# A change to a kernel

A Trainium2 kernel in Tile. Each change is traced through the code before it is run; then its result is given, and at the end why.

## The inputs

From the reference program:

~~~python
D_MODEL = 1024
BATCH = 1
SEQ = 1024
DEPTH = 1
MIX_WIDTH = D_MODEL
ATT_WIDTH = MIX_WIDTH // 2
GMLP_WIDTH = MIX_WIDTH - ATT_WIDTH
ATT_HEAD_DIM = 64
N_ATT_HEADS = ATT_WIDTH // ATT_HEAD_DIM
N_GMLP_GROUPS = 8
GMLP_GROUP_DIM = GMLP_WIDTH // N_GMLP_GROUPS
CHUNK = 128
Q_BLOCK = 128
D_FF = 2816
CONV_WIDTH = 3
EPS = 1e-6
Q_END = ATT_WIDTH
K_END = 2 * ATT_WIDTH
V_END = 3 * ATT_WIDTH
U_END = V_END + GMLP_WIDTH
G_END = U_END + GMLP_WIDTH
IN_COLS = G_END + N_ATT_HEADS
kernel_name = "fox_gmlp_convffn_hybrid"
_drawn_inputs = setup_inputs
def setup_inputs(seed: int = 0) -> dict:
    key = jax.random.key(seed)
    ks = jax.random.split(key, 16)
    f32 = jnp.float32
    x = jax.random.normal(ks[0], (BATCH, SEQ, D_MODEL), f32)
    norm_mix_g = 1.0 + 0.02 * jax.random.normal(ks[1], (DEPTH, D_MODEL), f32)
    w_in = jax.random.normal(ks[2], (DEPTH, D_MODEL, IN_COLS), f32) * D_MODEL ** -0.5
    b_forget = 2.0 + 0.5 * jax.random.normal(ks[3], (DEPTH, N_ATT_HEADS), f32)
    gmlp_norm_g = 1.0 + 0.02 * jax.random.normal(ks[4], (DEPTH, GMLP_WIDTH), f32)
    w_spatial = jax.random.normal(ks[5], (DEPTH, N_GMLP_GROUPS, CHUNK, CHUNK), f32) * CHUNK ** -0.5
    b_spatial = 1.0 + 0.1 * jax.random.normal(ks[6], (DEPTH, N_GMLP_GROUPS, CHUNK), f32)
    w_out = jax.random.normal(ks[7], (DEPTH, MIX_WIDTH, D_MODEL), f32) * MIX_WIDTH ** -0.5
    norm_ffn_g = 1.0 + 0.02 * jax.random.normal(ks[8], (DEPTH, D_MODEL), f32)
    w_up = jax.random.normal(ks[9], (DEPTH, D_MODEL, 2 * D_FF), f32) * D_MODEL ** -0.5
    conv_w = jax.random.normal(ks[10], (DEPTH, CONV_WIDTH, 2 * D_FF), f32) * CONV_WIDTH ** -0.5
    conv_b = 0.01 * jax.random.normal(ks[11], (DEPTH, 2 * D_FF), f32)
    w_down = jax.random.normal(ks[12], (DEPTH, D_FF, D_MODEL), f32) * D_FF ** -0.5
    norm_final_g = 1.0 + 0.02 * jax.random.normal(ks[13], (D_MODEL,), f32)
    return {"x": x, "norm_mix_g": norm_mix_g, "w_in": w_in, "b_forget": b_forget,
            "gmlp_norm_g": gmlp_norm_g, "w_spatial": w_spatial, "b_spatial": b_spatial,
            "w_out": w_out, "norm_ffn_g": norm_ffn_g, "w_up": w_up, "conv_w": conv_w,
            "conv_b": conv_b, "w_down": w_down, "norm_final_g": norm_final_g}
def setup_inputs(seed=0):
    import zlib
    import numpy as np
    out = dict(_drawn_inputs(seed))
    spreads = {}
    factors = {'norm_mix_g': 3.543,
     'gmlp_norm_g': 8.0,
     'norm_ffn_g': 4.552,
     'conv_b': 22.153,
     'norm_final_g': 7.537}
    for name, (base, spread) in spreads.items():
        noise = np.random.default_rng([zlib.crc32(name.encode()), seed]).standard_normal(out[name].shape)
        drawn = base * np.exp(spread * noise) if base else spread * noise
        out[name] = __import__('jax').numpy.asarray(drawn.astype(out[name].dtype))
    for name, factor in factors.items():
        out[name] = (out[name] * factor).astype(out[name].dtype)
    return out
~~~

## The kernel

This version passes the check below. Parts that the changes do not touch are left out, as marked.

~~~python
from contextlib import ExitStack
import concourse.bass as bass
import concourse.tile as tile
from concourse import mybir
from concourse.masks import make_identity
from concourse._compat import with_exitstack
F32 = mybir.dt.float32
F32R = mybir.dt.float32r
BF16 = mybir.dt.bfloat16
AF = mybir.ActivationFunctionType
ALU = mybir.AluOpType
AX = mybir.AxisListType
P = 128
EPS = 1e-6
BIG = 3.0e38
# ... lines 16 to 32 stand in the diff
    ps1 = ExitStack()
    psa = ps1.enter_context(tc.tile_pool(name="psa", bufs=4, space=bass.MemoryType.PSUM))
    uid = [0]
    def nm(s):
        uid[0] += 1
# ... lines 38 to 45 stand in the diff
        return psa.tile([P, 512], F32, tag=FTAG, bufs=FB, name=nm("pf"))
    def sbank():
        return psa.tile([P, 512], F32, tag="s", name=nm("ps"))
    def f32(ap):
        return ap.bitcast(F32)
# ... lines 51 to 58 stand in the diff
    lim = cst.tile([P, 1], F32, name="lim")
    dve.memset(eps, EPS)
    dve.memset(one, 1.0)
    dve.memset(lim, BIG)
    ident = cst.tile([P, P], F32, name="ident")
    make_identity(nc, ident)
    identb = cst.tile([P, P], BF16, name="identb")
    dve.tensor_copy(identb, ident)
    maskb = cst.tile([P, P], BF16, name="maskb")
# ... lines 68 to 75 stand in the diff
    ncq = cst.tile([P, 8, 8], F32, name="ncq")
    qd = drm.tile([8, 2, 64, 1024], F32, name="qd")
# ... lines 78 to 84 stand in the diff
        if len(XTAG[k]) == 1:
            t = sb(XTAG[k][0], [P, 2, 1024], F32R)
            return t[:, 0, :], t[:, 1, :]
        return tuple(sb(g, [P, 1024], F32R) for g in XTAG[k])
    X = [None] * 8
    def load_x(k):
        xr = sb("raw", [P, 1024])
        X[k] = xtile(k)
        parts = [(0, 512), (512, 1024)] if k == 0 else [(0, 1024)]
        for a, b in parts:
            sp.dma_start(out=xr[:, a:b], in_=xT[k * P:(k + 1) * P, a:b])
        for a, b in parts:
            act.activation(X[k][0][:, a:b], xr[:, a:b], AF.Copy, scale=g1[:, k:k + 1])
            dve.scalar_tensor_tensor(out=X[k][1][:, a:b], in0=xr[:, a:b], scalar=g1[:, k:k + 1],
                                     in1=f32(X[k][0][:, a:b]), op0=ALU.mult, op1=ALU.subtract)
    def split_w(src, hl, hi_eng="act", lo_eng="dve"):
        h, l = hl
        if hi_eng == "act":
            act.copy(h, src)
        elif hi_eng == "pool":
            pool.tensor_copy(h, src)
        else:
            dve.tensor_copy(h, src)
        eng = dve if lo_eng == "dve" else pool
        eng.tensor_tensor(out=l, in0=src, in1=f32(h), op=ALU.subtract)
    def tm_block(bi, first, evac):
        banks = ([bank() for _ in range(BB)] + ([fbank()] if FTAG == 'f' else [])
                 + [sbank() for _ in range(4)])
        for kk in range(4):
            if first:
                load_x(2 * kk)
            wr = sb("raw", [P, 2, 512])
            whl = sb("whl", [P, 2, 2, 512], F32R)
            if first and kk == 0:
                for j in range(2):
                    sp.dma_start(out=wr[:, j, :], in_=wtm[bi, kk, :, j, :])
                    split_w(wr[:, j, :], (whl[:, 0, j, :], whl[:, 1, j, :]))
            else:
                sp.dma_start(out=wr, in_=wtm[bi, kk])
                split_w(wr, (whl[:, 0], whl[:, 1]))
            if first:
                load_x(2 * kk + 1)
            for j in range(2):
                k = 2 * kk + j
                for tt in range(8):
                    xs = slice(tt * P, (tt + 1) * P)
                    pe.matmul(banks[tt], X[k][0][:, xs], whl[:, 0, j, :], start=(k == 0), stop=False)
                    pe.matmul(banks[tt], X[k][0][:, xs], whl[:, 1, j, :], start=False, stop=False)
                    pe.matmul(banks[tt], X[k][1][:, xs], whl[:, 0, j, :], start=False, stop=(k == 7))
        for tt in range(8):
            evac(tt, banks[tt])
    def rstd_pass():
        for c in range(4):
            xa = sb("A", [P, 2, 1024])
            sp.dma_start(out=xa, in_=xtok[2 * c * P:(2 * c + 2) * P, :].rearrange("(j p) d -> p j d", p=P))
            for j in range(2):
                tt = 2 * c + j
                act.activation(xa[:, j, :], xa[:, j, :], AF.Square, accum_out=ss1[:, tt:tt + 1])
        act.activation(rstd1, ss1, AF.Sqrt, bias=eps[:, 0:1], scale=1.0 / 1024)
        dve.reciprocal(rstd1, rstd1)
    vgt = []
    def evac_vg(tt, ps):
        if tt % 4 == 0:
            vgt.append(sb("G", [P, 4, 512]))
        act.activation(vgt[tt // 4][:, tt % 4, :], ps, AF.Gelu_apprx_tanh, scale=rstd1[:, tt:tt + 1])
    ut = []
    def evac_u(tt, ps):
        if tt % 4 == 0:
            ut.append(sb("A", [P, 4, 512]))
        act.activation(ut[tt // 4][:, tt % 4, :], ps, AF.Gelu_apprx_tanh, scale=rstd1[:, tt:tt + 1])
    V = []
    def evac_v(tt, ps):
        if tt % 2 == 0:
            V.append(sb("V", [P, 2, 8, 2, 64], F32R))
        v = V[tt // 2]
        p3 = ps.rearrange("p (h d) -> p h d", h=8)
        act.activation(v[:, tt % 2, :, 0, :], p3, AF.Copy, scale=rstd1[:, tt:tt + 1])
        dve.scalar_tensor_tensor(out=v[:, tt % 2, :, 1, :], in0=p3, scalar=rstd1[:, tt:tt + 1],
                                 in1=f32(v[:, tt % 2, :, 0, :]), op0=ALU.mult, op1=ALU.subtract)
    pend = []
    tm_block(0, True, lambda tt, ps: pend.append((tt, ps)))
    rstd_pass()
    for tt, ps in pend:
        evac_vg(tt, ps)
    vgs = [None] * 4
    def gate_norm():
        gms = cst.tile([P, 64], F32, name="gms")
        gg = sb("raw", [P, 512])
        sp.dma_start(out=gg, in_=ggain.to_broadcast((P, 512)))
        for hf in range(2):
            sq = sb("G", [P, 4, 512])
            pool.tensor_tensor(out=sq, in0=vgt[hf], in1=vgt[hf], op=ALU.mult)
            dve.tensor_reduce(out=gms[:, hf * 32:(hf + 1) * 32],
                              in_=sq.rearrange("p t (g d) -> p (t g) d", d=64), axis=AX.X, op=ALU.add)
        act.activation(gms, gms, AF.Sqrt, bias=eps[:, 0:1], scale=1.0 / 64)
        dve.reciprocal(gms, gms)
        for c in range(4):
            vgs[c] = sb("H", [P, 2, 2, 8, 64], F32R)
        for hf in range(2):
            v3 = vgt[hf].rearrange("p t (g d) -> p (t g) d", d=64)
            dve.tensor_tensor(out=v3, in0=v3,
                              in1=gms[:, hf * 32:(hf + 1) * 32].unsqueeze(2).to_broadcast((P, 32, 64)),
# ... lines 187 to 189 left out
            for c in range(4):
                src = vgt[hf][:, :, c * P:(c + 1) * P].rearrange("p t (g d) -> p g t d", g=2)
                h = vgs[c][:, 0, :, hf * 4:hf * 4 + 4, :]
                l = vgs[c][:, 1, :, hf * 4:hf * 4 + 4, :]
                act.copy(h, src)
                dve.tensor_tensor(out=l, in0=src, in1=f32(h), op=ALU.subtract)
    gate_norm()
    tm_block(1, False, evac_u)
    rb = sb("G", [P, 1024])
    pst = bank()
    pe.transpose(pst[0:8, 0:P], rstd1, ident)
    rbt = sb("raw", [8, P])
    dve.tensor_copy(rbt, pst[0:8, 0:P])
    sp.dma_start(out=rbd, in_=rbt)
    sp.dma_start(out=rb, in_=rbd.rearrange("a b -> (a b)").unsqueeze(0).to_broadcast((P, 1024)))
    tm_block(2, False, evac_v)
    def forget():
        wf_sb = sb("raw", [P, 8, 8])
        sp.dma_start(out=wf_sb, in_=wf)
        sp.dma_start(out=bf_sb, in_=bfv)
        wf_hl = sb("raw", [P, 8, 64], F32R)
        pool.memset(f32(wf_hl), 0.0)
        dve.tensor_copy(wf_hl[:, :, 0:8], wf_sb)
        dve.tensor_tensor(out=wf_hl[:, :, 32:40], in0=wf_sb, in1=f32(wf_hl[:, :, 0:8]), op=ALU.subtract)
        z = sb("raw", [8, 1024])
        e = sb("raw", [8, 1024])
        for hf in range(2):
            ts_ = slice(hf * 512, hf * 512 + 512)
            ps = bank()
            for k in range(8):
                for s in range(2):
                    pe.matmul(ps[0:64, :], wf_hl[:, k, :], X[k][s][:, ts_], start=(k == 0 and s == 0),
                              stop=(k == 7 and s == 1))
            act.copy(z[:, ts_], ps[32:40, :])
            dve.tensor_tensor(out=z[:, ts_], in0=ps[0:8, :], in1=z[:, ts_], op=ALU.add)
        dve.tensor_tensor(out=z, in0=z, in1=rb[0:8, :], op=ALU.mult)
        dve.tensor_scalar(out=z, in0=z, scalar1=bf_sb[:, 0:1], scalar2=None, op0=ALU.add)
        dve.scalar_tensor_tensor(out=e, in0=z, scalar=-1.0, in1=z, op0=ALU.mult, op1=ALU.max)
        act.activation(e, e, AF.Exp, scale=-1.0)
        act.activation(e, e, AF.Ln, bias=one[0:8, 0:1])
        dve.tensor_scalar(out=z, in0=z, scalar1=-1.0, scalar2=0.0, op0=ALU.mult, op1=ALU.max)
        dve.tensor_tensor(out=z, in0=z, in1=e, op=ALU.add)
        dve.tensor_tensor_scan(out=e, data0=z, data1=z, initial=0.0, op0=ALU.add, op1=ALU.bypass)
        sp.dma_start(out=ncd, in_=e)
        ps = bank()
        for tt in range(8):
            pe.transpose(ps[:, tt * 8:(tt + 1) * 8], e[:, tt * P:(tt + 1) * P], ident[0:8, 0:8])
        dve.tensor_copy(ncq, ps[:, 0:64])
    forget()
    sgT = [None] * 4
    def spatial():
        wr = sb("raw", [P, 8, P])
        sp.dma_start(out=wr, in_=wsp)
        pool.affine_select(out=wr, in_=wr, pattern=[[0, 8], [1, P]], compare_op=ALU.is_ge,
                           fill=0.0, base=0, channel_multiplier=-1)
        ws = sb("whl", [P, 2, 8, P], F32R)
        split_w(wr, (ws[:, 0], ws[:, 1]))
        for g in range(8):
            c, j = g // 2, g % 2
            ps = bank()
# ... lines 250 to 252 left out
            for hf in range(2):
                u3 = ut[hf][:, :, g * 64:(g + 1) * 64]
                dve.scalar_tensor_tensor(out=u3, in0=ps[:, hf * 256:(hf + 1) * 256].rearrange("p (t d) -> p t d", d=64),
                                         scalar=bs[:, g:g + 1], in1=u3, op0=ALU.add, op1=ALU.mult)
        for c in range(4):
            sgT[c] = sb("G", [P, 2, 1024], F32R)
            for hf in range(2):
                ps = bank()
                for t in range(4):
                    pe.transpose(ps[:, t * P:(t + 1) * P], ut[hf][:, t, c * P:(c + 1) * P], ident)
                o = slice(hf * 512, hf * 512 + 512)
                act.copy(sgT[c][:, 0, o], ps)
                dve.tensor_tensor(out=sgT[c][:, 1, o], in0=ps, in1=f32(sgT[c][:, 0, o]), op=ALU.subtract)
    def qk_proj(p):
        for w in range(2):
            wr = sb("raw", [P, 1024])
            sp.dma_start(out=wr, in_=wqk[2 * p + w])
            whl = sb("whl", [P, 2, 1024], F32R)
            split_w(wr, (whl[:, 0], whl[:, 1]))
            pss = [sbank(), sbank()]
            for k in range(8):
                ks = slice(k * P, (k + 1) * P)
                for wi, xi in ((0, 0), (0, 1), (1, 0)):
                    for hf in range(2):
                        o = slice(hf * 512, hf * 512 + 512)
                        pe.matmul(pss[hf], whl[:, wi, ks], X[k][xi][:, o], start=(k == 0 and wi == 0 and xi == 0),
                                  stop=(k == 7 and wi == 1))
            st = sb("H", [P, 2, 1024])
            for hf in range(2):
                o = slice(hf * 512, hf * 512 + 512)
                dve.scalar_tensor_tensor(out=st[:, 1, o], in0=pss[hf], scalar=(-0.125 if w == 0 else 1.0),
                                         in1=rb[:, o], op0=ALU.mult, op1=ALU.mult)
            act.copy(st[:, 0, :].bitcast(F32R), st[:, 1, :])
            pool.tensor_tensor(out=st[:, 1, :], in0=st[:, 1, :], in1=st[:, 0, :], op=ALU.subtract)
            dst = qd if w == 0 else kd
            for j in range(2):
                sp.dma_start(out=dst[2 * p + j].rearrange("s d t -> d s t"), in_=st[j * 64:(j + 1) * 64])
    qk_proj(0)
    spatial()
    for p in range(1, 4):
# ... lines 293 to 299 stand in the diff
        A, B = sb("x1", [P, 1024], F32R), sb("x1", [P, 1024], F32R)
        nck, B2 = sb("x2", [P, 1024]), sb("x2", [P, 1024], F32R)
        sp.dma_start(out=f32(A), in_=qd[h].rearrange("s d t -> (s d) t"))
        sp.dma_start(out=f32(B), in_=kd[h].rearrange("s d t -> (s d) t"))
        sp.dma_start(out=nck, in_=ncd[h:h + 1, :].to_broadcast((P, 1024)))
        sp.dma_start(out=f32(B2[0:64, :]), in_=kd[h, 1])
        sp.dma_start(out=f32(B2[64:128, :]), in_=kd[h, 0])
        if hh == 0:
            attF[p] = sb("H", [P, 2, 1024])
        rs = sml.tile([P, 8], F32, tag="rs", name=nm("rs"))
        po = None
        tlow = sb("H", [P, 10 * P])
        for i in order:
            w1, w2 = (2 * i + 1) * P, (2 * i + 2) * P
            tp = tlow[:, 3 * i * P:3 * i * P + w1 + w2] if i < 2 else sb(TTAG[i], [P, w1 + w2])
            tj = (tp[:, 0:w1], tp[:, w1:w1 + w2])
            for jj in range(2):
                j = 2 * i + jj
                n = (j + 1) * P
                qs = slice(j * P, (j + 1) * P)
                t = tj[jj]
                pool.tensor_scalar(out=t, in0=nck[:, 0:n], scalar1=-1.0, scalar2=ncq[:, j, h:h + 1],
                                   op0=ALU.mult, op1=ALU.add)
                mn = sml.tile([P, 2], F32, tag="mn", name=nm("mn"))
                lo_ = lim[:, 0:1]
                for c in range(0, n, 512):
                    e = min(n, c + 512)
                    last = e == n
                    ps = sbank()
                    pe.matmul(ps[:, 0:e - c], A[:, qs], B[:, c:e], start=True, stop=False)
                    pe.matmul(ps[:, 0:e - c], A[:, qs], B2[:, c:e], start=False, stop=not last)
                    if last:
                        pe.matmul(ps[:, e - c - P:e - c], identb, maskb, start=False, stop=True)
                    m = mn[:, c // 512:c // 512 + 1]
                    dve.tensor_tensor_reduce(out=t[:, c:e], in0=ps[:, 0:e - c], in1=t[:, c:e], scale=1.0,
                                             scalar=lo_, op0=ALU.add, op1=ALU.min, accum_out=m)
                    lo_ = m
                act.activation(t, t, AF.Exp, bias=lo_, scale=-1.0, accum_out=rs[:, j:j + 1])
            for _ in range(FILL[4 * h + list(order).index(i)]):
                next(filler, None)
            if i % 2 == 0:
                po = bank()
            oc = (i % 2) * 256
            for k0 in range(0, 2 * i + 2, 2):
                pt = sb("pt", [P, 2, 512], F32R)
                ptr = bank()
                diag = k0 == 2 * i
                blocks = [(k0, 0, 0), (k0, 1, 128)] + ([(k0 + 1, 1, 256)] if diag else
                                                      [(k0 + 1, 0, 256), (k0 + 1, 1, 384)])
                w = 384 if diag else 512
                for k, jj, c in blocks:
                    pe.transpose(ptr[:, c:c + P], tj[jj][:, k * P:(k + 1) * P], ident)
                act.copy(pt[:, 0, 0:w], ptr[:, 0:w])
                dve.tensor_tensor(out=pt[:, 1, 0:w], in0=ptr[:, 0:w], in1=f32(pt[:, 0, 0:w]), op=ALU.subtract)
                for k in (k0, k0 + 1):
                    lhs = V[k // 2][:, k % 2, h, :, :].rearrange("p s d -> p (s d)")
                    half = k == 2 * i + 1
                    o = (k - k0) * 256
                    n = 128 if half else 256
                    oo = oc + (128 if half else 0)
                    for s in range(2):
                        pe.matmul(po[:, oo:oo + n], lhs, pt[:, s, o:o + n], start=(k == 0 and s == 0),
                                  stop=(s == 1 and half))
            if i % 2 == 1:
                hf = i // 2
                o = slice(hf * 512, hf * 512 + 512)
                r = slice(hh * 64, hh * 64 + 64)
                act.copy(attF[p][r, 0, o], po[64:128, :])
                dve.tensor_tensor(out=attF[p][r, 0, o], in0=po[0:64, :], in1=attF[p][r, 0, o], op=ALU.add)
        ptr = bank()
        rt = sb("t01", [8, P])
        dve.reciprocal(rs, rs)
        pe.transpose(ptr[0:8, 0:P], rs, ident)
        act.copy(rt, ptr[0:8, 0:P])
        sp.dma_start(out=rsd[h], in_=rt)
        sp.dma_start(out=attF[p][hh * 64:hh * 64 + 64, 1, :],
                     in_=rsd[h].rearrange("a b -> (a b)").unsqueeze(0).to_broadcast((64, 1024)))
        if hh == 1:
            attT[p] = sb("A" if p < 2 else "G", [P, 2, 1024], F32R)
            f = attF[p]
            pool.tensor_tensor(out=f[:, 0, :], in0=f[:, 0, :], in1=f[:, 1, :], op=ALU.mult)
# ... lines 381 to 558 stand in the diff
    x = g["x"][0]
    w_in = g["w_in"][0]
    kp = w_in.reshape(8, P, 2568)
    tm = np.stack([kp[:, :, 2048:2560], kp[:, :, 1536:2048], kp[:, :, 1024:1536]])
    tm = tm.reshape(3, 4, 2, P, 512).transpose(0, 1, 3, 2, 4)
    qk = np.stack([kp[:, :, (b % 2) * 512 + (b // 2) * P:(b % 2) * 512 + (b // 2 + 1) * P] for b in range(8)])
    qk = qk.transpose(0, 2, 1, 3).reshape(8, P, 1024)
    wf = kp[:, :, 2560:2568].transpose(1, 0, 2)
# ... lines 567 to 590 stand in the diff
~~~

## The check

Each version is built for the chip and then run in the instruction-level simulator with its race detector on. The run must end, and the outputs must be finite and agree with the reference within bounds. A version can fail by a data race, a semaphore race, a deadlock, NaN or inf, wrong values, a read of memory that it has not written, or a refusal by the build. The simulator fills memory that was never written with NaN and refuses most reads of bytes that still belong to an earlier tile. Tile gives a tile its slot at its first write; tiles of one tag take their slots in the order in which the code first writes them, while other ready work may be reordered; a deadlock over slots is found when the kernel is built.

## Change 1, to the kernel above

~~~diff
--- before.py
+++ after.py
@@ -16,17 +16,18 @@
 NFF = 22
 FILLS = [1, 2] * 10 + [2] + [0] * 11
 FCFG = ("b", 4, 4)
-C_G1, C_G2, C_GF, C_BS, C_CW = 0, 8, 16, 24, 32
+C_G1, C_BS, C_CW = 0, 8, 16
 C_CB = C_CW + 44 * 3
 C_N = C_CB + 44
 @with_exitstack
 def block_kernel(ctx: ExitStack, tc: tile.TileContext, xT, xtok, wtm, wqk, wf, cpk, bfv,
-                 ggain, wsp, wout, wup, wdn, outT):
+                 ggain, g2r, gfr, wsp, woa, wos, wup, wdn, out):
     nc = tc.nc
     act, dve, pool, pe, sp = nc.scalar, nc.vector, nc.gpsimd, nc.tensor, nc.sync
     cst = ctx.enter_context(tc.tile_pool(name="cst", bufs=1))
     sml = ctx.enter_context(tc.tile_pool(name="sml", bufs=4))
-    big = ctx.enter_context(tc.tile_pool(name="big", bufs=1))
+    early = tc.alloc_tile_pool(name="early", bufs=1)
+    late = tc.alloc_tile_pool(name="late", bufs=1, side="right")
     drm = ctx.enter_context(tc.tile_pool(name="drm", bufs=1, space=bass.MemoryType.DRAM))
     FILL = FILLS
     FTAG, FB, BB = FCFG
@@ -38,8 +39,9 @@
         return f"{s}_{uid[0]}"
     BUFS = {"at": 3, "x1": 4, "x2": 4, "t3": 1, "t2": 1, "t01": 1, "pt": 3, "V": 4, "H": 4, "G": 4, "A": 2,
             "whl": 2, "raw": 3}
+    LATE = ("A", "G", "whl", "raw", "pt")
     def sb(tag, shape, dt=F32):
-        return big.tile(shape, dt, tag=tag, bufs=BUFS[tag], name=nm(tag))
+        return (late if tag in LATE else early).tile(shape, dt, tag=tag, bufs=BUFS[tag], name=nm(tag))
     def bank():
         return psa.tile([P, 512], F32, tag="b", bufs=BB, name=nm("pb"))
     def fbank():
@@ -51,8 +53,6 @@
     cp = cst.tile([P, C_N], F32, name="cp")
     sp.dma_start(out=cp, in_=cpk)
     g1 = cp[:, C_G1:C_G1 + 8]
-    g2 = cp[:, C_G2:C_G2 + 8]
-    gf = cp[:, C_GF:C_GF + 8]
     bs = cp[:, C_BS:C_BS + 8]
     eps = cst.tile([P, 1], F32, name="eps")
     one = cst.tile([P, 1], F32, name="one")
@@ -68,8 +68,6 @@
     pool.memset(maskb, 0.0)
     pool.affine_select(out=maskb, in_=maskb, pattern=[[-1, P]], compare_op=ALU.is_ge,
                        fill=BIG, base=0, channel_multiplier=1)
-    ones = cst.tile([P, P], F32R, name="ones")
-    pool.memset(f32(ones), 1.0)
     bf_sb = cst.tile([8, 1], F32, name="bf_sb")
     rstd1 = cst.tile([P, 8], F32, name="rstd1")
     ss1 = cst.tile([P, 8], F32, name="ss1")
@@ -78,7 +76,9 @@
     kd = drm.tile([8, 2, 64, 1024], F32, name="kd")
     rbd = drm.tile([8, P], F32, name="rbd")
     ncd = drm.tile([8, 1024], F32, name="ncd")
-    hpd = drm.tile([4, P, 2, 1024], F32, name="hpd")
+    hpd = drm.tile([8, P, 1024], F32, name="hpd")
+    h2d = drm.tile([8, P, 1024], F32, name="h2d")
+    hx = drm.tile([NFF // 2, 7, P, 512], F32, name="hx")
     rsd = drm.tile([8, 8, P], F32, name="rsd")
     XTAG = [("x1", "x1"), ("x1", "x1"), ("x2", "x2"), ("x2", "x2"), ("t3",), ("t2",), ("t01", "pt"), ("pt", "pt")]
     def xtile(k):
@@ -293,7 +293,6 @@
         qk_proj(p)
     attT = [None] * 4
     attF = [None] * 4
-    hT = [None] * 4
     TTAG = ["t01", "t01", "t2", "t3"]
     def att_head(h, order=(0, 1, 2, 3)):
         p, hh = h // 2, h % 2
@@ -381,178 +380,317 @@
             act.copy(attT[p][:, 0, :], f[:, 0, :])
             pool.tensor_tensor(out=attT[p][:, 1, :], in0=f[:, 0, :], in1=f32(attT[p][:, 0, :]), op=ALU.subtract)
     def sg_out():
-        for dp in range(4):
-            wr = sb("raw", [P, 2, 512])
-            sp.dma_start(out=wr, in_=wout[1, dp])
-            whl = sb("whl", [P, 2, 2, 512], F32R)
-            split_w(wr, (whl[:, 0], whl[:, 1]), "act", "pool")
-            for j in range(2):
-                D = 2 * dp + j
-                hs = sb("raw", [P, 1024])
-                sp.dma_start(out=hs, in_=xT[D * P:(D + 1) * P, :])
-                for hf in range(2):
-                    o = slice(hf * 512, hf * 512 + 512)
-                    ps = fbank()
-                    for k in range(4):
-                        ks = slice(k * P, (k + 1) * P)
-                        pe.matmul(ps, whl[:, 0, j, ks], sgT[k][:, 0, o], start=(k == 0), stop=False)
-                        pe.matmul(ps, whl[:, 0, j, ks], sgT[k][:, 1, o], start=False, stop=False)
-                        pe.matmul(ps, whl[:, 1, j, ks], sgT[k][:, 0, o], start=False, stop=(k == 3))
-                    dve.tensor_tensor(out=hs[:, o], in0=ps, in1=hs[:, o], op=ALU.add)
-                    if hf == 1:
-                        sp.dma_start(out=hpd[dp, :, j, :], in_=hs)
-                    yield
+        for hf in range(2):
+            o = slice(hf * 512, hf * 512 + 512)
+            whs = []
+            for kp in range(2):
+                wr = sb("raw", [P, 2, 512])
+                sp.dma_start(out=wr, in_=wos[hf, kp])
+                whl = sb("whl", [P, 2, 2, 512], F32R)
+                split_w(wr, (whl[:, 0], whl[:, 1]), "act", "pool")
+                whs.append(whl)
+            for tt in range(8):
+                ts_ = slice(tt * P, (tt + 1) * P)
+                hs = sb("raw", [P, 512])
+                sp.dma_start(out=hs, in_=xtok[ts_, o])
+                ps = fbank()
+                for k in range(4):
+                    w = whs[k // 2]
+                    pe.matmul(ps, sgT[k][:, 0, ts_], w[:, 0, k % 2, :], start=(k == 0), stop=False)
+                    pe.matmul(ps, sgT[k][:, 0, ts_], w[:, 1, k % 2, :], start=False, stop=False)
+                    pe.matmul(ps, sgT[k][:, 1, ts_], w[:, 0, k % 2, :], start=False, stop=(k == 3))
+                dve.tensor_tensor(out=hs, in0=ps, in1=hs, op=ALU.add)
+                sp.dma_start(out=hpd[tt, :, o], in_=hs)
+                yield
     filler = sg_out()
     for h in range(8):
         att_head(h)
-    xn = [None] * 8
+    for _ in filler:
+        pass
     wo = []
-    for dp in range(4):
-        wr = sb("raw", [P, 2, 512])
-        sp.dma_start(out=wr, in_=wout[0, dp])
-        whl = sb("whl" if dp < 2 else "V", [P, 2, 2, 512], F32R)
+    for k in range(4):
+        wr = sb("raw", [P, 1024])
+        sp.dma_start(out=wr, in_=woa[k])
+        whl = sb("whl" if k < 2 else "G", [P, 2, 1024], F32R)
         split_w(wr, (whl[:, 0], whl[:, 1]), "act", "pool")
         wo.append(whl)
-    for dp in range(4):
-        hT[dp] = sb("H", [P, 2, 1024])
-        sp.dma_start(out=hT[dp], in_=hpd[dp])
-    def row_rstd(acc, hl, rrow, n, ps):
-        act.copy(hl[0], acc)
-        dve.tensor_tensor(out=hl[1], in0=acc, in1=f32(hl[0]), op=ALU.subtract)
-        pe.matmul(ps[:, 0:n], ones, hl[0], start=True, stop=False)
-        pe.matmul(ps[:, 0:n], ones, hl[1], start=False, stop=True)
-        act.activation(rrow, ps[:, 0:n], AF.Sqrt, bias=eps[:, 0:1], scale=1.0 / 1024)
-        dve.reciprocal(rrow, rrow)
-    nt = sb("G", [P, 4, 512])
-    nt2 = sb("G", [P, 4, 512], F32R)
-    for hf in range(2):
-        o = slice(hf * 512, hf * 512 + 512)
-        acc = nt[:, hf, :]
-        for D in range(8):
-            dp, j = D // 2, D % 2
+    ss2 = cst.tile([P, 8], F32, name="ss2")
+    early.release()
+    upl = tc.alloc_tile_pool(name="upl", bufs=1, reuse_waits="tile")
+    xtp = tc.alloc_tile_pool(name="xtp", bufs=1, reuse_waits="tile")
+    g2b = xtp.tile([P, 1024], F32, name="g2b")
+    sp.dma_start(out=g2b, in_=g2r.to_broadcast((P, 1024)))
+    XB = {}
+    for n in ("B11", "B21"):
+        XB[n] = upl.tile([P, 2, 4, 512], F32R, tag="x" + n, name="x" + n)
+    def ut_(pool_, tag, shape, dt, bufs):
+        return pool_.tile(shape, dt, tag=tag, bufs=bufs, name=nm(tag))
+    xt = {n: xtp.tile([P, 4, 512], F32, tag="xt" + n, name="xt" + n) for n in ("B11", "B21", "B12", "B22")}
+    h2 = [None] * 8
+    def wout(tt):
+        ts_ = slice(tt * P, (tt + 1) * P)
+        h2[tt] = sb("pt", [P, 1024])
+        sp.dma_start(out=h2[tt], in_=hpd[tt])
+        for hf in range(2):
+            o = slice(hf * 512, hf * 512 + 512)
             ps = bank()
             for k in range(4):
-                ks = slice(k * P, (k + 1) * P)
-                pe.matmul(ps, wo[dp][:, 0, j, ks], attT[k][:, 0, o], start=(k == 0), stop=False)
-                pe.matmul(ps, wo[dp][:, 0, j, ks], attT[k][:, 1, o], start=False, stop=False)
-                pe.matmul(ps, wo[dp][:, 1, j, ks], attT[k][:, 0, o], start=False, stop=(k == 3))
-            hv = hT[dp][:, j, o]
-            dve.tensor_tensor(out=hv, in0=ps, in1=hv, op=ALU.add)
-            if D == 0:
-                act.activation(acc, hv, AF.Square)
+                pe.matmul(ps, attT[k][:, 0, ts_], wo[k][:, 0, o], start=(k == 0), stop=False)
+                pe.matmul(ps, attT[k][:, 0, ts_], wo[k][:, 1, o], start=False, stop=False)
+                pe.matmul(ps, attT[k][:, 1, ts_], wo[k][:, 0, o], start=False, stop=(k == 3))
+            dve.tensor_tensor(out=h2[tt][:, o], in0=ps, in1=h2[tt][:, o], op=ALU.add)
+        sp.dma_start(out=h2d[tt], in_=h2[tt])
+        sq = sb("raw", [P, 1024])
+        act.activation(sq, h2[tt], AF.Square, accum_out=ss2[:, tt:tt + 1])
+        r = ss2[:, tt:tt + 1]
+        act.activation(r, r, AF.Sqrt, bias=eps[:, 0:1], scale=1.0 / 1024)
+        dve.reciprocal(r, r)
+        dve.scalar_tensor_tensor(out=h2[tt], in0=h2[tt], scalar=r, in1=g2b, op0=ALU.mult, op1=ALU.mult)
+    def flip(tt):
+        half = "1" if tt < 4 else "2"
+        c = (tt % 4) * P
+        for kh in range(2):
+            ps = sbank()
+            for j in range(4):
+                k = 4 * kh + j
+                pe.transpose(ps[:, j * P:(j + 1) * P], h2[tt][:, k * P:(k + 1) * P], ident)
+            dst = xt["B%d%s" % (kh + 1, half)][:, :, c:c + P]
+            p3 = ps.rearrange("p (k t) -> p k t", k=4)
+            if kh == 0:
+                act.copy(dst, p3)
             else:
-                act.activation(nt[:, 2, :], hv, AF.Square)
-                dve.tensor_tensor(out=acc, in0=acc, in1=nt[:, 2, :], op=ALU.add)
-        rrow = nt[:, hf, :]
-        row_rstd(acc, (nt2[:, 2 * hf, :], nt2[:, 2 * hf + 1, :]), rrow, 512, bank())
-        for D in range(8):
-            if hf == 0:
-                xn[D] = xtile(D)
-            hv = hT[D // 2][:, D % 2, o]
-            tmp = sb("raw", [P, 512])
-            dve.scalar_tensor_tensor(out=tmp, in0=hv, scalar=g2[:, D:D + 1], in1=rrow, op0=ALU.mult, op1=ALU.mult)
-            act.copy(xn[D][0][:, o], tmp)
-            eng = dve if D % 2 else pool
-            eng.tensor_tensor(out=xn[D][1][:, o], in0=tmp, in1=f32(xn[D][0][:, o]), op=ALU.subtract)
+                dve.tensor_copy(dst, p3)
+    def xsplit(n, src):
+        act.copy(XB[n][:, 0], src)
+        dve.tensor_tensor(out=XB[n][:, 1], in0=src, in1=f32(XB[n][:, 0]), op=ALU.subtract)
+    for tt in range(8):
+        wout(tt)
+        if tt >= 1:
+            flip(tt - 1)
+        if tt == 4:
+            xsplit("B11", xt["B11"])
+            xsplit("B21", xt["B21"])
+    flip(7)
     ps1.close()
-    psd = ctx.enter_context(tc.tile_pool(name="psd", bufs=2, space=bass.MemoryType.PSUM))
-    psb = ctx.enter_context(tc.tile_pool(name="psb", bufs=4, space=bass.MemoryType.PSUM))
-    def bank():
-        return psb.tile([P, 512], F32, tag="b", name=nm("pb"))
-    def dbl():
-        return psd.tile([P, 1024], F32, tag="d", name=nm("pd"))
-    acts = [None] * NFF
-    wds = [None] * NFF
-    def up(i):
-        ca = sb("A", [P, 2, 1024])
-        whls = []
-        for s in range(2):
-            wr = sb("raw", [P, 1024])
-            sp.dma_start(out=wr, in_=wup[i, s])
-            whl = sb("V", [P, 2, 1024], F32R)
-            split_w(wr, (whl[:, 0], whl[:, 1]), "act", "pool")
-            whls.append(whl)
-        pss = [dbl(), dbl()]
-        def mm(s, k, hf):
+    late.release()
+    upr = tc.alloc_tile_pool(name="upr", bufs=1, side="right", reuse_waits="tile")
+    for n in ("T2", "T3", "T1", "T4", "B22"):
+        XB[n] = upr.tile([P, 2, 4, 512], F32R, tag="x" + n, name="x" + n)
+    psu = tc.alloc_tile_pool(name="psu", bufs=2, space=bass.MemoryType.PSUM, reuse_waits="tile")
+    def combos():
+        b11, b12, b21, b22 = (xt[n] for n in ("B11", "B12", "B21", "B22"))
+        dve.tensor_tensor(out=b11, in0=b11, in1=b12, op=ALU.subtract)
+        xsplit("B22", b22)
+        dve.tensor_tensor(out=b12, in0=b22, in1=b12, op=ALU.subtract)
+        dve.tensor_tensor(out=b22, in0=b22, in1=b11, op=ALU.add)
+        xsplit("T2", b22)
+        xsplit("T3", b12)
+        xsplit("T1", b11)
+        pool.tensor_tensor(out=b21, in0=b22, in1=b21, op=ALU.subtract)
+        xsplit("T4", b21)
+    def product(ps, w, xb, first, last):
+        n = 0
+        for k in range(4):
             ks = slice(k * P, (k + 1) * P)
-            o = slice(hf * 512, hf * 512 + 512)
             for wi, xi in ((0, 0), (0, 1), (1, 0)):
-                pe.matmul(pss[s][:, o], whls[s][:, wi, ks], xn[k][xi][:, o], start=(k == 0 and wi == 0 and xi == 0),
-                          stop=(k == 7 and wi == 1))
-        def conv(s):
-            ps = pss[s]
-            ch = s * NFF + i
-            c = ca[:, s, :]
-            w = [cp[:, C_CW + ch * 3 + t:C_CW + ch * 3 + t + 1] for t in range(3)]
-            act.activation(c, ps, AF.Identity, bias=cp[:, C_CB + ch:C_CB + ch + 1], scale=w[2])
-            dve.scalar_tensor_tensor(out=c[:, 1:1024], in0=ps[:, 0:1023], scalar=w[1], in1=c[:, 1:1024],
-                                     op0=ALU.mult, op1=ALU.add)
-            dve.scalar_tensor_tensor(out=c[:, 2:1024], in0=ps[:, 0:1022], scalar=w[0], in1=c[:, 2:1024],
-                                     op0=ALU.mult, op1=ALU.add)
-        if i == 0:
-            for hf in range(2):
-                for s in range(2):
-                    for k in range(8):
-                        mm(s, k, hf)
-            conv(0)
-            conv(1)
+                pe.matmul(ps, w[:, wi, ks], xb[:, xi, k, :], start=(first and n == 0), stop=(n == 11),
+                          skip_group_check=True)
+                n += 1
+    def upw(i):
+        wr = ut_(upl, "wr", [P, 4, 512], F32, 2)
+        sp.dma_start(out=wr, in_=wup[i])
+        a21, a22, a11, a12 = (wr[:, j, :] for j in range(4))
+        s = [ut_(upl, "sg", [P, 512], F32, 5) for _ in range(4)]
+        pool.tensor_tensor(out=s[0], in0=a21, in1=a22, op=ALU.add)
+        pool.tensor_tensor(out=s[1], in0=s[0], in1=a11, op=ALU.add)
+        pool.tensor_tensor(out=s[2], in0=a21, in1=a11, op=ALU.add)
+        pool.tensor_tensor(out=s[3], in0=s[1], in1=a12, op=ALU.add)
+        out = {}
+        for n, src in (("A11", a11), ("S2", s[1]), ("A12", a12), ("S3", s[2]), ("S1", s[0]), ("A22", a22), ("S4", s[3])):
+            t = ut_(upl, "wh", [P, 2, 512], F32R, 9)
+            split_w(src, (t[:, 0], t[:, 1]))
+            out[n] = t
+        return out
+    def psq(tag):
+        return psu.tile([P, 512], F32, tag=tag, name=nm("q" + tag))
+    HID = [None] * NFF
+    def up_a(i, w):
+        qa = psq("a")
+        x1 = ut_(pst_[0], "u", [P, 512], F32, 5)
+        ha = ut_(pst_[0], "h", [P, 1024], F32, 3)
+        product(qa, w["A11"], XB["B11"], True, True)
+        act.copy(x1, qa)
+        return qa, x1, ha
+    def up_a2(i, w, st):
+        qa, x1, ha = st
+        product(qa, w["A12"], XB["B21"], False, True)
+        act.copy(ha[:, 0:512], qa)
+    def conv(h, c, ch):
+        w = [cp[:, C_CW + ch * 3 + t:C_CW + ch * 3 + t + 1] for t in range(3)]
+        act.activation(c, h, AF.Identity, bias=cp[:, C_CB + ch:C_CB + ch + 1], scale=w[2])
+        dve.scalar_tensor_tensor(out=c[:, 1:1024], in0=h[:, 0:1023], scalar=w[1], in1=c[:, 1:1024],
+                                 op0=ALU.mult, op1=ALU.add)
+        dve.scalar_tensor_tensor(out=c[:, 2:1024], in0=h[:, 0:1022], scalar=w[0], in1=c[:, 2:1024],
+                                 op0=ALU.mult, op1=ALU.add)
+    def up_b(i, w, st, early_a2):
+        qa, x1, ha = st
+        pp = pst_[0]
+        qb = psq("b")
+        product(qb, w["S2"], XB["T2"], True, True)
+        u2 = ut_(pp, "u", [P, 512], F32, 5)
+        dve.tensor_tensor(out=u2, in0=qb, in1=x1, op=ALU.subtract)
+        if not early_a2:
+            up_a2(i, w, st)
+        qc = psq("c")
+        product(qc, w["S3"], XB["T3"], True, True)
+        u3 = ut_(pp, "u", [P, 512], F32, 5)
+        dve.tensor_tensor(out=u3, in0=u2, in1=qc, op=ALU.subtract)
+        qd_ = psq("d")
+        product(qd_, w["S1"], XB["T1"], True, True)
+        hg = ut_(pp, "h", [P, 1024], F32, 3)
+        dve.tensor_tensor(out=hg[:, 512:1024], in0=u3, in1=qd_, op=ALU.subtract)
+        product(qc, w["A22"], XB["T4"], False, True)
+        dve.tensor_tensor(out=hg[:, 0:512], in0=u2, in1=qc, op=ALU.subtract)
+        cg = ut_(pp, "cg", [P, 1024], F32, 1)
+        conv(hg, cg, NFF + i)
+        act.activation(cg, cg, AF.Silu)
+        product(qd_, w["S4"], XB["B22"], False, True)
+        dve.tensor_tensor(out=ha[:, 512:1024], in0=qd_, in1=u2, op=ALU.subtract)
+        ca = ut_(pp, "ca", [P, 1024], F32, 3)
+        conv(ha, ca, i)
+        dve.tensor_tensor(out=ca, in0=ca, in1=cg, op=ALU.mult)
+        HID[i] = ca
+        p_ = i // 2
+        if i % 2 == 0:
+            sp.dma_start(out=hx[p_, 0], in_=ca[:, 0:512])
         else:
-            for s in range(2):
-                for k in range(8):
-                    for hf in range(2):
-                        mm(s, k, hf)
-                conv(s)
-        act.activation(ca[:, 1, :], ca[:, 1, :], AF.Silu)
-        dve.tensor_tensor(out=ca[:, 0, :], in0=ca[:, 0, :], in1=ca[:, 1, :], op=ALU.mult)
-        a = sb("G", [P, 2, 1024], F32R)
-        acts[i] = a
-        split_w(ca[:, 0, :], (a[:, 0, :], a[:, 1, :]))
-        wr = sb("raw", [P, 1024])
-        sp.dma_start(out=wr, in_=wdn[i * P:(i + 1) * P, :])
-        whl = sb("whl", [P, 2, 1024], F32R)
-        split_w(wr, (whl[:, 0], whl[:, 1]), "act", "pool")
-        wds[i] = whl
-    def down(i0, hfs=(0, 1), after=None):
-        ffs = (i0, i0 + 1)
-        order = [(D, hf) for D in range(8) for hf in hfs]
-        for D, hf in order:
-            o = slice(hf * 512, hf * 512 + 512)
-            ds_ = slice(D * P, (D + 1) * P)
-            ps = bank()
-            n = 0
-            for f in ffs:
-                for wi, xi in ((0, 0), (0, 1), (1, 0)):
-                    pe.matmul(ps, wds[f][:, wi, ds_], acts[f][:, xi, o], start=(n == 0), stop=(n == 5))
+            sp.dma_start(out=hx[p_, 1], in_=ca[:, 0:512])
+            sp.dma_start(out=hx[p_, 2], in_=ca[:, 512:1024])
+            e, o = HID[i - 1], ca
+            s = [ut_(pp, "hs", [P, 512], F32, 3) for _ in range(4)]
+            dve.tensor_tensor(out=s[0], in0=e[:, 512:1024], in1=o[:, 512:1024], op=ALU.add)
+            dve.tensor_tensor(out=s[1], in0=s[0], in1=e[:, 0:512], op=ALU.add)
+            dve.tensor_tensor(out=s[2], in0=e[:, 0:512], in1=e[:, 512:1024], op=ALU.add)
+            dve.tensor_tensor(out=s[3], in0=s[1], in1=o[:, 0:512], op=ALU.add)
+            for j in range(4):
+                sp.dma_start(out=hx[p_, 3 + j], in_=s[j])
+    W0 = upw(0)
+    combos()
+    xtp.release()
+    pst_ = [tc.alloc_tile_pool(name="pst", bufs=1, reuse_waits="tile")]
+    W1 = upw(1)
+    sts = []
+    for i, w in ((0, W0), (1, W1)):
+        st = up_a(i, w)
+        sts.append(st)
+        up_a2(i, w, st)
+    up_b(0, W0, sts[0], True)
+    up_b(1, W1, sts[1], True)
+    for i in range(2, NFF):
+        w = upw(i)
+        up_b(i, w, up_a(i, w), False)
+    upr.release()
+    pst_[0].release()
+    upl.release()
+    psu.release()
+    dn = ctx.enter_context(tc.tile_pool(name="dn", bufs=1, reuse_waits="tile"))
+    psd = ctx.enter_context(tc.tile_pool(name="psd", bufs=1, space=bass.MemoryType.PSUM, reuse_waits="tile"))
+    NP = NFF // 2
+    gfb = dn.tile([P, 1024], F32, name="gfb")
+    ssf = dn.tile([P, 8, 2], F32, name="ssf")
+    banks = [psd.tile([P, 512], F32, name="k%d" % j) for j in range(8)]
+    def dt_(tag, shape, dt, bufs):
+        return dn.tile(shape, dt, tag=tag, bufs=bufs, name=nm(tag))
+    wd = [dn.tile([P, 4, 512], F32, name="wd%d" % p_) for p_ in range(NP)]
+    y = [None] * 8
+    XI = {"A11": 0, "A12": 1, "A22": 2, "S1": 3, "S2": 4, "S3": 5, "S4": 6}
+    def wload(p_, b):
+        sp.dma_start(out=wd[p_][:, b, :], in_=wdn[(2 * p_ + b // 2) * P:(2 * p_ + b // 2 + 1) * P, (b % 2) * 512:(b % 2) * 512 + 512])
+    def dprod(xn_, wsrc, bk, first, wb=None):
+        for p_ in range(NP):
+            xr = dt_("xr", [P, 512], F32, 4)
+            sp.dma_start(out=xr, in_=hx[p_, XI[xn_]])
+            if wb is not None:
+                wload(p_, wb)
+            xh = dt_("xh", [P, 2, 512], F32R, 4)
+            split_w(xr, (xh[:, 0], xh[:, 1]))
+            src = wsrc(p_)
+            wh = dt_("wh", [P, 2, 512], F32R, 4)
+            split_w(src, (wh[:, 0], wh[:, 1]))
+            for m in range(4):
+                ms = slice(m * P, (m + 1) * P)
+                n = 0
+                for xi, wi in ((0, 0), (0, 1), (1, 0)):
+                    pe.matmul(banks[bk + m], xh[:, xi, ms], wh[:, wi, :], start=(first and p_ == 0 and n == 0),
+                              stop=(p_ == NP - 1 and n == 2), skip_group_check=True)
                     n += 1
-            hv = hT[D // 2][:, D % 2, o]
-            dve.tensor_tensor(out=hv, in0=ps, in1=hv, op=ALU.add)
-            if after is not None:
-                after(D, hf, hv)
-    up(0)
-    up(1)
-    for g in range(NFF // 2):
-        if g + 1 < NFF // 2:
-            up(2 * g + 2)
-        if g < NFF // 2 - 1:
-            down(2 * g)
-            up(2 * g + 3)
-    nt = sb("V", [P, 4, 512])
-    nt2 = sb("V", [P, 4, 512], F32R)
-    for hf in range(2):
-        o = slice(hf * 512, hf * 512 + 512)
-        acc = nt[:, hf, :]
-        def after(D, hf, hv):
-            if D == 0:
-                act.activation(acc, hv, AF.Square)
-            else:
-                act.activation(nt[:, 2, :], hv, AF.Square)
-                dve.tensor_tensor(out=acc, in0=acc, in1=nt[:, 2, :], op=ALU.add)
-        down(NFF - 2, (hf,), after)
-        row_rstd(acc, (nt2[:, 2 * hf, :], nt2[:, 2 * hf + 1, :]), acc, 512, bank())
-        for D in range(8):
-            hv = hT[D // 2][:, D % 2, o]
-            dve.scalar_tensor_tensor(out=hv, in0=hv, scalar=gf[:, D:D + 1], in1=acc, op0=ALU.mult, op1=ALU.mult)
-            sp.dma_start(out=outT[D * P:(D + 1) * P, o], in_=hv)
+    def blk(b):
+        return lambda p_: wd[p_][:, b, :]
+    def t1(p_):
+        d = wd[p_]
+        pool.tensor_tensor(out=d[:, 0, :], in0=d[:, 0, :], in1=d[:, 1, :], op=ALU.subtract)
+        return d[:, 0, :]
+    def t2(p_):
+        d = wd[p_]
+        pool.tensor_tensor(out=d[:, 0, :], in0=d[:, 3, :], in1=d[:, 0, :], op=ALU.add)
+        return d[:, 0, :]
+    def t3(p_):
+        d = wd[p_]
+        pool.tensor_tensor(out=d[:, 1, :], in0=d[:, 3, :], in1=d[:, 1, :], op=ALU.subtract)
+        return d[:, 1, :]
+    def t4(p_):
+        d = wd[p_]
+        pool.tensor_tensor(out=d[:, 2, :], in0=d[:, 0, :], in1=d[:, 2, :], op=ALU.subtract)
+        return d[:, 2, :]
+    lo, hi = slice(0, 512), slice(512, 1024)
+    dprod("A11", blk(0), 0, True, 0)
+    x1 = [dt_("x1", [P, 512], F32, 4) for _ in range(4)]
+    x3 = [dt_("x3", [P, 512], F32, 4) for _ in range(4)]
+    u2 = [dt_("u2", [P, 512], F32, 4) for _ in range(4)]
+    for m in range(4):
+        act.copy(x1[m], banks[m])
+    dprod("S4", blk(3), 4, True, 3)
+    sp.dma_start(out=gfb, in_=gfr.to_broadcast((P, 1024)))
+    for tt in range(8):
+        y[tt] = dn.tile([P, 1024], F32, name="y%d" % tt)
+        sp.dma_start(out=y[tt], in_=h2d[tt])
+    for m in range(4):
+        act.copy(x3[m], banks[4 + m])
+    dprod("A12", blk(2), 0, False, 2)
+    for m in range(4):
+        dve.tensor_tensor(out=y[m][:, lo], in0=banks[m], in1=y[m][:, lo], op=ALU.add)
+        act.activation(u2[m], y[m][:, lo], AF.Square, accum_out=ssf[:, m, 0:1])
+    for p_ in range(NP):
+        wload(p_, 1)
+    dprod("S1", t1, 4, False)
+    for m in range(4):
+        dve.tensor_tensor(out=x3[m], in0=x3[m], in1=banks[4 + m], op=ALU.subtract)
+        dve.tensor_tensor(out=y[m][:, hi], in0=banks[4 + m], in1=y[m][:, hi], op=ALU.add)
+        pool.tensor_tensor(out=y[4 + m][:, hi], in0=y[4 + m][:, hi], in1=x3[m], op=ALU.add)
+    dprod("S2", t2, 0, True)
+    def finish(tt, sq):
+        r = ssf[:, tt, 0:1]
+        dve.tensor_tensor(out=r, in0=r, in1=ssf[:, tt, 1:2], op=ALU.add)
+        act.activation(r, r, AF.Sqrt, bias=eps[:, 0:1], scale=1.0 / 1024)
+        dve.reciprocal(r, r)
+        dve.scalar_tensor_tensor(out=y[tt], in0=y[tt], scalar=r, in1=gfb, op0=ALU.mult, op1=ALU.mult)
+        sp.dma_start(out=out[tt * P:(tt + 1) * P, :], in_=y[tt])
+    for m in range(4):
+        dve.tensor_tensor(out=u2[m], in0=banks[m], in1=x1[m], op=ALU.subtract)
+        pool.tensor_tensor(out=y[m][:, hi], in0=y[m][:, hi], in1=u2[m], op=ALU.subtract)
+        act.activation(x1[m], y[m][:, hi], AF.Square, accum_out=ssf[:, m, 1:2])
+        finish(m, None)
+        pool.tensor_tensor(out=y[4 + m][:, lo], in0=y[4 + m][:, lo], in1=u2[m], op=ALU.add)
+    dprod("S3", t3, 4, True)
+    for m in range(4):
+        dve.tensor_tensor(out=u2[m], in0=u2[m], in1=banks[4 + m], op=ALU.subtract)
+        pool.tensor_tensor(out=y[4 + m][:, hi], in0=y[4 + m][:, hi], in1=u2[m], op=ALU.add)
+        act.activation(x3[m], y[4 + m][:, hi], AF.Square, accum_out=ssf[:, 4 + m, 1:2])
+    dprod("A22", t4, 4, False)
+    for m in range(4):
+        dve.tensor_tensor(out=y[4 + m][:, lo], in0=y[4 + m][:, lo], in1=banks[4 + m], op=ALU.subtract)
+        act.activation(x3[m], y[4 + m][:, lo], AF.Square, accum_out=ssf[:, 4 + m, 0:1])
+        finish(4 + m, None)
 def layouts(inp):
     import numpy as np
     g = {n: np.asarray(a) for n, a in inp.items()}
@@ -567,24 +705,26 @@
     cw = g["conv_w"][0].reshape(3, 44, P).transpose(2, 1, 0).reshape(P, 132)
     cb = g["conv_b"][0].reshape(44, P).T
     col = lambda v: v.reshape(8, P).T
-    cpk = np.concatenate([col(g["norm_mix_g"][0]), col(g["norm_ffn_g"][0]), col(g["norm_final_g"]),
-                          g["b_spatial"][0].T, cw, cb], axis=1)
-    wo = g["w_out"][0].reshape(2, 4, P, 4, 2, P).transpose(0, 3, 2, 4, 1, 5).reshape(2, 4, P, 2, 512)
-    wu = g["w_up"][0].reshape(8, P, 2, NFF, P).transpose(3, 2, 1, 0, 4).reshape(NFF, 2, P, 1024)
+    cpk = np.concatenate([col(g["norm_mix_g"][0]), g["b_spatial"][0].T, cw, cb], axis=1)
+    w_out = g["w_out"][0]
+    woa = w_out[:512].reshape(4, P, 1024)
+    wos = w_out[512:].reshape(2, 2, P, 2, 512).transpose(3, 0, 2, 1, 4)
+    wu = g["w_up"][0].reshape(2, 4, P, 2, NFF, P).transpose(4, 2, 3, 0, 1, 5)[:, :, ::-1].reshape(NFF, P, 4, 512)
     r = {"xT": x.T, "xtok": x, "wtm": tm, "wqk": qk, "wf": wf, "cpk": cpk,
          "bfv": g["b_forget"][0].reshape(8, 1), "ggain": g["gmlp_norm_g"][0].reshape(1, 512),
-         "wsp": g["w_spatial"][0].transpose(2, 0, 1), "wout": wo, "wup": wu, "wdn": g["w_down"][0]}
+         "g2r": g["norm_ffn_g"][0].reshape(1, 1024), "gfr": g["norm_final_g"].reshape(1, 1024),
+         "wsp": g["w_spatial"][0].transpose(2, 0, 1), "woa": woa, "wos": wos, "wup": wu, "wdn": g["w_down"][0]}
     return {n: np.ascontiguousarray(a) for n, a in r.items()}
 def kernel(**inputs):
     import numpy as np
     import concourse.bacc as bacc
     from concourse.bass_utils import run_bass_kernel_spmd
     arrays = layouts(inputs)
-    nc = bacc.Bacc("TRN2", target_bir_lowering=False, num_devices=1)
+    nc = bacc.Bacc("TRN2", target_bir_lowering=False, num_devices=1, dynamic_dma_scratch_size=1024)
     args = {n: nc.dram_tensor(n, a.shape, mybir.dt.from_np(a.dtype), kind="ExternalInput").ap()
             for n, a in arrays.items()}
-    args["outT"] = nc.dram_tensor("outT", (1024, 1024), F32, kind="ExternalOutput").ap()
+    args["out"] = nc.dram_tensor("out", (1024, 1024), F32, kind="ExternalOutput").ap()
     with tile.TileContext(nc) as tc:
         block_kernel(tc, **args)
     r = run_bass_kernel_spmd(nc, [arrays], core_ids=[0])
-    return np.ascontiguousarray(r.results[0]["outT"].T)[None]
+    return np.ascontiguousarray(r.results[0]["out"])[None]
~~~

### Trace

1. Hunks in order.
 - Constants: `cp` drops g2/gf columns, `C_BS=8`, `C_CW=16`.
 - `big` becomes `early` (left) and `late` (right: A, G, whl, raw, pt).
 - `ones` goes; DRAM `hpd` is reshaped; `h2d` and `hx` are new.
 - `sg_out` is rewritten token-major, with 16 yields.
 - Out projection becomes `wout`/`flip`, with pools `upl`, `xtp`, `upr`, `psu`, `pst`.
 - The up projection uses seven products (`combos`, `upw`, `up_a`, `up_b`).
 - The down projection uses seven products (`dprod`, `t1`..`t4`) in pools `dn` and `psd`.
 - Host layouts change, the DMA scratch is 1024, and the output is `out`.

2. Constants. `cpk` is 8+8+132+44 = 192 columns = `C_N`. `bs` at 8 matches `b_spatial.T`, and conv weights start at 16. No use of `g2`, `gf` or `ones` remains in the new tail.

3. Does SBUF hold the worst overlap? Early: x1 16, x2 16, t3 8, t2 8, t01 4, V 32, H 32 = 116 KiB. Late: 16+32+16+12+12 = 88 KiB. After `early.release()`, `upl` holds B11/B21 32, wr 16, sg 10, wh 36 = 94 KiB, and `xtp` holds 4+32 = 36 KiB. Left plus late is 218 KiB = 223232 B. `cst` in 32 B units: 768+512+256+256+256+256 plus seven 32 B tiles = 2528. `sml` is 256. The sum is 226016 B. With 224 KiB active (the Trainium skill's SBUF page) less 1024, about 228,200 B remain, so about 2,200 B are spare. Later, 94+80 (`upr`)+44 (`pst`: 10+12+4+12+6) is again 218 KiB. `dn`: 4+88+8+16+16+24+32 = 188 KiB plus `ssf`. All fit. No Pool-issued DMA stands in the printed lines.

4. PSUM: psa b4+s4 = 8 banks. `psu` has a,b,c,d by 2 = 8. `psd` has 8. Each opens after the former is closed, with `reuse_waits="tile"`. Left releases go xtp, then pst, then upl, each on top of its stack; right goes late, then upr.

5. `sg_out`. `wos` axes after the transpose are hf, kp, P, j, col, so `wos[hf, kp]` is [P,2,512] and k=2kp+j matches `w[:, 0, k % 2, :]`. The output is [token, D], added to `xtok[ts_, o]`. `whl` has two slots: hf=1 waits for the hf=0 matmuls, all earlier. The 16 yields run out at entry 11 of FILLS (h=2), before `attT[2]` first takes a G slot in h=5. `for _ in filler` finds nothing.

6. G slots afterwards: sgT0..3 are dead, then attT2, attT3, wo2, wo3: four. `wo[0:2]` take whl. None of them is early, so does anything read an early tile after the release? `wout` reads attT (A, G), wo and h2 (pt), all late. Closed.

7. `wout`/`flip`. `h2[tt]` is written by DMA from `hpd[tt]`, added to, stored to `h2d`, then scaled in place; the write after the DMA read is a tracked dependency. At most two h2 tiles plus one incoming fit in three pt slots. flip(0) writes columns 0:128 of B11 (k 0-3) and B21 (k 4-7); flip(3) columns 384:512; flip(7) ends B12/B22. `xsplit("B11")` at tt=4 follows flip(3), so all columns are written.

8. `combos` order: b11=B11−B12; B22 is split before it is overwritten; b12=B22−B12; b22=B22+B11−B12; T2, T3, T1 split; b21=T2−B21. Host `wup` flips s, so j=0,1 are gate k-halves (a21, a22) and j=2,3 value halves (a11, a12). Columns kk*128+c match `w[:, wi, ks]`.

9. Are the signs right? S1=A21+A22, S2=S1+A11, S3=A21+A11, S4=S2+A12. u2=S2T2−A11B11. With T2=B11−B12+B22, u2=A21B11−A21B12+A21B22+A22B11−A22B12+A22B22−A11B12+A11B22. u3=u2−(A21+A11)(B22−B12)=A21B11+A22B11−A22B12+A22B22. Minus S1(B11−B12) gives A21B12+A22B22, the gate's second half. u3−A22(T2−B21)=A21B11+A22B21, its first half. S1T1+S4B22−u2 reduces to A11B12+A12B22, the value's second half. The signs hold.

10. Are PSUM continuations safe? `qc` starts with S3·T3, is read for u3, then continues with start=False. The skill's PSUM page says a non-first matmul accumulates where bits are set and permits a synchronised mid-group read. Each q tile owns its bank, so no other start clears it. `skip_group_check=True` covers the group check.

11. Slots that wait on later code. `wh` has 9: W0 takes 7, W1's A11 and S2 fill it, and W1's A12 waits on W0's A11, read by up_a(0), which needs nothing of W1. W1's S3 waits on up_a2(0), its S1 on up_a(1), its S4 on up_b(0). No cycle. sg: 4 per trip of 5, freed by splits. h: ha0, ha1, hg0 fill 3; hg1 waits on conv of hg0 or ha0. u: x1_0, x1_1, u2, u3, u2 fill 5; the next waits on x1_0, read by the first u2.

12. `hs` has three slots for four tiles. s[3] waits on a release such as s[0], whose last reader is `sp.dma_start(out=hx[p_, 3 + j], in_=s[j])`, later in the code. That DMA needs s[0] only and is not a write to the hs tag, so it can be scheduled ahead. No cycle. For i≥2, wh slots wait on prior trips alone.

13. Down. hx 0,1,2 are A11, A12, A22; 3..6 are s0..s3 = S1..S4, as XI has it; p_ runs 0..10 and all seven are written. `wd` block b is row tile 2p+b//2, column half b%2. Block 0 is used before t1 overwrites it, block 2 before t4, block 1 is loaded before t1; t3 runs after t1 and t2. Banks 0-3: A11, copied to x1, plus A12, then restarted with S2. Banks 4-7: S4, copied to x3, plus S1, restarted with S3, plus A22. x3−banks = −S1T1 goes to y[4+m] hi; y[m] hi gets banks then −u2. These match step 9.

14. Norms: ssf[:,m,0] and [:,m,1] are both written before finish(m), and likewise for 4+m. Junk outputs u2, x1, x3 are overwritten after their readers or before a full rewrite. Pool operands are all in SBUF; PSUM is read by ACT and DVE only, one PSUM input each.

15. Left-out lines 187-189 and 250-252 are unchanged by the diff. The riskiest new access is the fourth `hs` tile with the wh carry-over, closed by the independent readers in steps 11 and 12; next is the SBUF margin of about 2,200 B. No fault is found, so the forecast is a pass, with some doubt on builder handling of the overlapping pools.

Verdict before the run: it passes the check (chance of passing: 84 in 100).

### Result

The version passed the check. It also gave the right result on a Trainium2 chip.

## Why change 1 passed

A near version deadlocked:

~~~text
DeadlockException: Deadlock detected!
Tile h_717_4298 (needed by I-4299, InstTensorTensor from kernel.py::551) is waiting for a slot of tag 'h' of pool 'pst' (bufs=2); all of that tag's slots are held by h_708_4199, h_711_4228.
Tile wr_805_4871 (needed by I-4872, InstDMACopy from kernel.py::501) is waiting for a slot of tag 'wr' of pool 'upl' (bufs=2); all of that tag's slots are held by wr_755_4574, wr_782_4729.
Tile u_748_4492 (needed by I-4493, InstTensorTensor from kernel.py::541) is waiting for a slot of tag 'u' of pool 'pst' (bufs=5); all of that tag's slots are held by u_713_4268, u_715_4283, u_721_4350, u_723_4365, u_745_4464.
[cut]
~~~

From that version to this one:

~~~diff
--- before.py
+++ after.py
@@ -415,10 +415,10 @@
         split_w(wr, (whl[:, 0], whl[:, 1]), "act", "pool")
         wo.append(whl)
-    g2b = cst.tile([P, 1024], F32, name="g2b")
-    sp.dma_start(out=g2b, in_=g2r.to_broadcast((P, 1024)))
     ss2 = cst.tile([P, 8], F32, name="ss2")
     early.release()
     upl = tc.alloc_tile_pool(name="upl", bufs=1, reuse_waits="tile")
     xtp = tc.alloc_tile_pool(name="xtp", bufs=1, reuse_waits="tile")
+    g2b = xtp.tile([P, 1024], F32, name="g2b")
+    sp.dma_start(out=g2b, in_=g2r.to_broadcast((P, 1024)))
     XB = {}
     for n in ("B11", "B21"):
@@ -518,5 +518,5 @@
         qa = psq("a")
         x1 = ut_(pst_[0], "u", [P, 512], F32, 5)
-        ha = ut_(pst_[0], "h", [P, 1024], F32, 2)
+        ha = ut_(pst_[0], "h", [P, 1024], F32, 3)
         product(qa, w["A11"], XB["B11"], True, True)
         act.copy(x1, qa)
@@ -548,5 +548,5 @@
         qd_ = psq("d")
         product(qd_, w["S1"], XB["T1"], True, True)
-        hg = ut_(pp, "h", [P, 1024], F32, 2)
+        hg = ut_(pp, "h", [P, 1024], F32, 3)
         dve.tensor_tensor(out=hg[:, 512:1024], in0=u3, in1=qd_, op=ALU.subtract)
         product(qc, w["A22"], XB["T4"], False, True)
~~~

The tightest place is tag `h` in `pst`. `up_a(0)` and `up_a(1)` both create `ha` before `up_b(0)` runs, and each `up_a2` writes `ha[:, 0:512]`, so two slots are held when `hg` is first written. `ha` of trip 0 is freed only after `conv(ha, ca, i)`. That needs `ha[:, 512:1024]`, made from `qd_` after the `S4` product, and that product accumulates into the bank which the write of `hg[:, 512:1024]` must read first. So `hg` cannot wait for `ha`.

With `bufs=2` this is a cycle. The message names it: counting `nm` calls from `h_708` and `h_711` (the two `ha`) gives `h_717` as trip 0's `hg`. The waits of `u_748` (trip 2's `u2`) and `wr_805` are likely downstream.

In this version `"h", [P, 1024], F32, 3` gives `hg` its own slot. Trip 1's `hg` then waits only on a finished `conv`. The deciding rule, from the message and the stated slot behaviour, is that a first write needs a slot whose holder can finish without it.

Moving `g2b` from `cst` to `xtp`, released before `pst` opens, frees 4096 B in the up phase. Only about 2,200 B are spare there, so the third slot would otherwise exceed the space by about 1,900 B (not run).

The trace in hindsight. The forecast was right. Step 11 decided it: "ha0, ha1, hg0 fill 3; hg1 waits on conv of hg0 or ha0" is the account that holds, and the near version shows what two slots do. Step 3's 226016 B recounts correctly. Step 15 ranked the fourth `hs` tile and the `wh` carry-over as riskiest, while the near run broke at `h`; step 11 had covered that tag without showing that a third slot is necessary. The result settles the doubts over the overlapping pools, the `hs` and `wh` waits and the PSUM continuations, on the chip as well. Step 15 set aside the left-out lines without resting on them.

To carry over. When a peeled prologue starts two trips before finishing the first, count per tag the tiles still live at the next first write, and check that one holder can be released without that write. When a slot is added, recount the space in the phase where its pool is open.
